# A change to a kernel

A Trainium2 kernel in raw Bass. Each change is traced through the code before it is run; then its result is given, and at the end why.

## The inputs

From the reference program:

~~~python
D_MODEL = 1024
BATCH = 1
SEQ = 128
DEPTH = 2
DEC_BATCH = 1
DEC_SEQ = 512
PAST_LEN = 128
GRID_W = 64
N_DIR = 2
N_ADA = 6
RMS_EPS = 1e-6
N_A_LAYERS = (DEPTH + 1) // 2
N_B_LAYERS = DEPTH // 2
A_HEADS = 8
A_DK = D_MODEL // 16
A_DV = D_MODEL // A_HEADS
A_CHUNK = 64
A_QK = A_HEADS * A_DK
A_V = A_HEADS * A_DV
A_COLS = 2 * A_QK + 2 * A_V + 2 * N_DIR * A_HEADS
B_HEAD_DIM = 64
B_HEADS = D_MODEL // B_HEAD_DIM
B_LORA_W = 64
B_LORA_A = 64
B_LORA_G = 128
B_DECAY_SCALE = 0.606531
B_LN_EPS = 64e-5
D_FF = 128 * ((8 * D_MODEL // 3 + 127) // 128)
N_EXPERTS = 8
TOP_K = 2
D_FF_EXPERT = D_FF // 2
kernel_name = 'bidir_mlstm_rwkv7_prefix_diffusion_step'
~~~

The reference program's inputs, by name, type and shape:

~~~text
x_prompt: float32 [1, 128, 1024]
x_sample: float32 [1, 512, 1024]
state_mlstm_C: float32 [1, 1, 2, 8, 64, 128]
state_mlstm_n: float32 [1, 1, 2, 8, 64]
state_mlstm_m: float32 [1, 1, 2, 8]
state_rwkv_S: float32 [1, 1, 2, 16, 64, 64]
c: float32 [1, 1024]
c_ctx: float32 [1024]
w_ada: float32 [2, 1024, 6144]
b_ada: float32 [2, 6144]
g_norm1: float32 [2, 1024]
g_norm2: float32 [2, 1024]
w_m_in: float32 [1, 1024, 3104]
b_m_in: float32 [1, 3104]
g_m_head: float32 [1, 1024]
w_m_out: float32 [1, 1024, 1024]
mu_rwkv: float32 [1, 6, 1024]
w_rkv: float32 [1, 3, 1024, 1024]
w_decay0: float32 [1, 2, 1024]
w_decay1: float32 [1, 2, 1024, 64]
w_decay2: float32 [1, 2, 64, 1024]
w_iclr0: float32 [1, 2, 1024]
w_iclr1: float32 [1, 2, 1024, 64]
w_iclr2: float32 [1, 2, 64, 1024]
w_gate1: float32 [1, 1024, 128]
w_gate2: float32 [1, 128, 1024]
k_k: float32 [1, 1024]
k_a: float32 [1, 1024]
r_k: float32 [1, 16, 64]
g_ln_x: float32 [1, 1024]
b_ln_x: float32 [1, 1024]
w_rwkv_out: float32 [1, 1024, 1024]
w_ff_gu: float32 [1, 1024, 5632]
w_ff_down: float32 [1, 2816, 1024]
w_router: float32 [1, 1024, 8]
b_router: float32 [1, 8]
w_exp_gu: float32 [1, 8, 1024, 2816]
w_exp_down: float32 [1, 8, 1408, 1024]
g_final: float32 [1024]
~~~

## The kernel

This version passes the check below. Parts that the changes do not touch are left out, as marked.

~~~python
from contextlib import ExitStack
import numpy as np
import concourse.bass as bass
from concourse import mybir
F32 = mybir.dt.float32
ALU = mybir.AluOpType
ACT = mybir.ActivationFunctionType
AX = mybir.AxisListType
P = 128
D = 1024
KT = D // P
LAT, CTX = 512, 128
# ... lines 13 to 16 left out
AH, DK, DV = 8, 64, 128
CH = TOK // P
BH, HD = 16, 64
# ... lines 20 to 22 left out
DFF = 2816
FT = DFF // P
NE = 8
ET = DFF // 2 // P
IN_TILES = 26
CAP = 192
# ... lines 29 to 34 stand in the diff
_at = 0
for _name, _w in (("ident", 128), ("ones", 128), ("headones", 128), ("headmean", 128), ("center", 128),
# ... lines 37 to 41 left out
VEC = {}
# ... lines 43 to 48 left out
N_VEC = _at
class Steps:
    def __init__(self, sem, names):
        self.sem, self.names, self.at = sem, names, {n: k + 1 for k, n in enumerate(names)}
        assert len(self.at) == len(names)
# ... lines 54 to 58 left out
    def wait(self, eng, name, lap=0):
        eng.wait_ge(self.sem, lap * len(self.names) + self.at[name])
# ... lines 61 to 157 left out
def build(nc, A):
    with ExitStack() as ctx:
# ... lines 160 to 166 left out
        vec = sb("vec", [P, N_VEC])
        wrouter = sb("wrouter", [P, KT, NE])
        scond = sb("scond", [P, KT, 32])
# ... lines 170 to 174 left out
        NA = 34560
        arena = sb("arena", [P, NA])
        PS = ctx.enter_context(nc.psum_tensor("PS", [P, 8, 512], F32))
        psf = PS[:].rearrange("p b n -> p (b n)")
        def cst(name, rows=slice(0, P)):
            a, w = CONST[name]
            return const[rows, a:a + w]
# ... lines 182 to 212 left out
        r.at = vaug_at + ADA_SLOTS * KT * 256 + 2 * 256
# ... lines 214 to 242 left out
        ada_region = arena[:, vaug_at:vaug_at + ADA_SLOTS * KT * 256 + 2 * 256]
# ... lines 244 to 249 stand in the diff
        hid_f = r(FT, TOK)
        sums_at = r.at
        ff_t = [r(KT // 2, HT) for _ in range(3)]
# ... lines 253 to 258 stand in the diff
        S1d, S2d, S4d = (r(FT // 2, P) for _ in range(3))
# ... lines 260 to 264 left out
        MA = r(UNITS, 2, HD)
        kbt_at = r.at
        KBt = r(UNITS, 2, HD)
        la_at = r.at
        LA = r(UNITS, 2, HD)
# ... lines 270 to 272 left out
        QM = r(UNITS, 2, HD)
        St = r(UNITS, HD)
        rkv1 = r(3, TOK)
        split = r.at
# ... lines 277 to 305 left out
        def eyes(i):
            return cst("eye64").unsqueeze(1).unsqueeze(1).to_broadcast([P, 2, len(PAIRS[i][0]), HD])
# ... lines 308 to 314 left out
        assert r.at <= split, (r.at, split)
        rkv_t = blocks(arena[:, r.at:], 3)
        assert r.at + 3 * KT // 2 * HT <= split + 3 * TOK
        r = Region()
        hn2 = r(KT, TOK)
        rout_t, rout_u = blocks(arena[:, 10 * TOK:], 3), rows4(arena[:, 16 * TOK:])
# ... lines 321 to 327 left out
        routed = r.at
# ... lines 329 to 331 left out
        r.at = routed
# ... lines 333 to 336 left out
        xe = r(KT, CAP)
# ... lines 338 to 343 stand in the diff
        slots_in, placed = sem("slots_in"), sem("placed")
# ... lines 345 to 348 left out
        ada_slab_ready = [sem(f"ada_slab_ready{k}") for k in range(ADA_SLOTS)]
        ada_slab1_ready = sem("ada_slab1_ready")
        ada_used, ada_copied, ada_t, ada_done = sem("ada_used"), sem("ada_copied"), sem("ada_t"), sem("ada_done")
# ... lines 352 to 354 left out
        norm_sq, norm_sum, norm_std = sem("norm_sq"), sem("norm_sum"), sem("norm_std")
# ... lines 356 to 373 left out
        mpe, mact, mdve, mpool = (Steps(sem(f"mlstm_{n}"), s) for n, s in zip(("pe", "act", "dve", "pool"), mlstm_steps()))
# ... lines 375 to 390 left out
        zeroed = sem("zeroed")
# ... lines 392 to 409 left out
        base, after = {}, []
        for name, slab_tiles in (("ada", [2] * 48), ("in", [2] * 13), ("mout", [2] * 4), ("ff", [2] * FT), ("ffd", [1] * 8),
                                 ("rkv", [2] * 12), ("lora", [2, 1]), ("rout", [2] * 4), ("moe", [2] * 15 * NE)):
            base[name] = after[-1] if after else 0
# ... lines 414 to 420 stand in the diff
            eng.wait_ge(slab_ready[n % RING], 16 * (n // RING + 1))
# ... lines 422 to 433 left out
        def ffd_slab(n):
            return ring[:, (FFD0 + n) % RING, :].rearrange("p (a kt n) -> p a kt n", a=2, kt=FT // 2)
# ... lines 436 to 439 left out
        def stream(sp, dram, first, count, width):
            n0 = slab_n["sp"]
            def load(k, slot):
                src = dram[k + first] if isinstance(k, int) else dram[bass.ds(k + first, 1)].rearrange("a p n -> p (a n)")
                sp.dma_start(ring[:, slot, 0:width], src).then_inc(slab_ready[slot], 16)
            need = lambda n: after[n - RING] if n >= RING else 0
            k = 0
            while k < count:
                rest = (count - k) // RING
                step = {need(n0 + k + RING * i + u) - need(n0 + k + RING * (i - 1) + u)
                        for i in range(1, rest) for u in range(RING)}
                if rest > 1 and len(step) == 1 and need(n0 + k) > 0:
                    grow = step.pop()
                    with sp.Fori(0, rest) as i:
                        for u in range(RING):
                            sp.wait_ge(tiles_done, i * grow + need(n0 + k + u))
                            load(i * RING + (k + u), (n0 + k + u) % RING)
                    k += rest * RING
                else:
                    if need(n0 + k):
                        sp.wait_ge(tiles_done, need(n0 + k))
                    load(k, (n0 + k) % RING)
                    k += 1
            slab_n["sp"] += count
# ... lines 464 to 473 left out
        def mm_tile(pe, a, w, src, kt_n, last_wait=None, each=None):
            for kt in range(kt_n):
# ... lines 476 to 479 left out
                for lo, hi in HALVES:
                    m = pe.matmul(acc(a)[:, lo:hi], w(kt), src(kt, lo, hi), start=kt == 0, stop=kt == kt_n - 1)
# ... lines 482 to 484 left out
        def _(sp):
            k8 = A["k8"]
            W8 = KT * 256
            def ada_load(g):
# ... lines 489 to 494 stand in the diff
            sp.dma_start(x[:], A["x"]).then_inc(loaded, 16)
# ... lines 496 to 502 left out
            sp.wait_ge(ada_used, 1)
            ada_load(2)
            sp.dma_start(wrouter[:], A["wrouter"]).then_inc(wrouter_in, 16)
            for k in range(IN_SLABS):
                if k + RING < IN_SLABS:
# ... lines 508 to 514 stand in the diff
            mdve.wait(sp, "m11")
            sp.dma_start(A["m_out"][0:32], gf[0:32, TOK - 1:TOK], allow_slow_non_contiguous=True).then_inc(out_done, 16)
# ... lines 517 to 519 left out
            in_dve.wait(sp, "C22", IN_SLABS - 1)
            in_act.wait(sp, "c1", IN_SLABS - 1)
# ... lines 522 to 532 stand in the diff
            stream(sp, k8, 99, 2, W8)
            sp.wait_ge(zero_stored, 16 * 4)
# ... lines 535 to 552 left out
            for j in range(KT):
# ... lines 554 to 556 left out
                else:
                    last_dve.wait(sp, "yg", KT - 2)
                    stream(sp, k8, 101, 1, W8)
# ... lines 560 to 562 left out
                if j + 2 < KT:
                    rkv_load(j + 2)
# ... lines 565 to 571 stand in the diff
                for k in range(per):
                    slot = (n0 + k) % RING
                    sp.wait_ge(tiles_done, e * 30 + after[n0 + k - RING])
                    if k < ET:
                        src = k8[bass.ds(e * ET + (105 + k), 1)].rearrange("a p n -> p (a n)")
                        w = W8
                    else:
                        src = A["exd"][bass.ds(e * 4 + (k - ET), 1)].rearrange("a p n -> p (a n)")
                        w = SLAB
                    sp.dma_start(ring[:, slot, 0:w], src).then_inc(slab_ready[slot], 16)
# ... lines 582 to 586 left out
        def _(pool):
            pool.wait_ge(loaded, 32)
            mpool.done(pool.memset(glow[0:64], 1.0), "ones")
            for d in range(2):
                rows = slice(32 * d, 32 * d + 32)
                heads = cst("ident")[rows, 32 * d:32 * d + AH].unsqueeze(2).to_broadcast([32, AH, 64])
# ... lines 593 to 596 left out
            def one_hot_rows(d):
                rows = cst("ident")[bot, 64 + d * 32:64 + d * 32 + AH]
                return pool.tensor_copy(ng[bot, d], rows.unsqueeze(2).to_broadcast([64, AH, P]))
            def spread(n):
                d, c = MGRP[n]
                pick = cst("ident")[0:64, d * 32:d * 32 + AH].unsqueeze(2).to_broadcast([64, AH, P])
                return pool.tensor_tensor(ng[0:64, d], pick, negG[0:64, c * P:(c + 1) * P].unsqueeze(1).to_broadcast([64, AH, P]), ALU.mult)
            def weigh_k(n):
                d, c = MGRP[n]
                return pool.tensor_tensor(kw[:, n % 2].rearrange("p (h k) -> p h k", h=AH), ktok[:, c].rearrange("p (h k) -> p h k", h=AH),
                                          colw[:, c, 0, d * 32:d * 32 + AH].unsqueeze(2).to_broadcast([P, AH, DK]), ALU.mult)
# ... lines 608 to 614 left out
            mpool.wait(pool, "hot1")
            mdve.wait(pool, "negG")
# ... lines 617 to 623 stand in the diff
            mdve.wait(pool, "cols1")
            mdve.wait(pool, "T14")
            mpool.done(weigh_k(0), "kw0")
            mpool.done(weigh_k(1), "kw1")
            for u in range(NU):
# ... lines 629 to 640 left out
                if hf == 0 and n - 2 in SECOND:
                    mact.wait(pool, f"rs{n - 2}")
                    hh = rows_of_heads(n - 2)
                    mpool.done(pool.tensor_tensor(hh, hh, ms[:, MGRP[n - 2][1]].unsqueeze(2).to_broadcast([P, AH, DV]), ALU.mult), f"hn{n - 2}")
            mdve.wait(pool, f"h{NU - 1}")
            mpool.done(add_back(NU - 1), f"add{NU - 1}")
            zeros = arena[:, NA - 3 * D:NA]
            pool.wait_ge(norm_std, 2)
            pool.memset(zeros, 0.0).then_inc(zeroed, 1)
            pool.wait_ge(zeroed, 1)
            for q in range(NE * CAP // (3 * P)):
                pool.dma_start(A["rows"].rearrange("(q p a) n -> q p (a n)", p=P, a=3)[q], zeros).then_inc(zero_stored, 16)
            pool.wait_ge(zero_stored, 16 * 4)
            for j in range(KT):
                off = lambda lv, n: cst("off")[:, OFF[lv] * HD:(OFF[lv] + 1) * HD].unsqueeze(1).to_broadcast([P, n, HD])
                off2 = cst("off")[:, 0:HD].unsqueeze(1).unsqueeze(1)
# ... lines 657 to 659 left out
                for i in range(3):
                    gram_dve.wait(pool, f"GB{i}", j)
                    masks.done(pool.tensor_tensor(of_pair(LTm[:, 0], i), of_pair(LA[:, :, 0], i), off2.to_broadcast([P, 2, len(PAIRS[i][0]), HD]), ALU.mult), f"off2{i}")
# ... lines 663 to 676 left out
            with pool.If(1 - dense):
                def rows(k, c):
                    return bass.IndirectOffsetOnAxis(ap=rows_i[:, k * CH + c:k * CH + c + 1].bitcast(mybir.dt.uint32), axis=0)
# ... lines 680 to 689 left out
        def _(pe):
# ... lines 691 to 702 left out
            def ada_group(group, bank):
                slab = ada_slab1 if group == 1 else ada_slab
                for q in range(4):
                    if group == 1:
                        pe.wait_ge(ada_slab1_ready, 64)
                    else:
                        pe.wait_ge(ada_slab_ready[q], 16 * max(group, 1))
                for kt in range(KT):
                    for q in range(4):
                        m = pe.matmul(PS[32 * q:32 * q + 32, bank, 0:256], scond[:, kt, :], slab[q][:, kt, :], start=kt == 0, stop=kt == KT - 1)
                m.then_inc(ada_used, 1)
            def ada_columns(group, bank):
                pe.wait_ge(ada_copied, group + 1)
# ... lines 716 to 721 stand in the diff
            ada_columns(1, 3)
# ... lines 723 to 730 left out
            def one_of_seven(name, k, n, src, tok, sums, each=None):
# ... lines 732 to 739 left out
                rhs = {"P1": src[:, 0:4, LO], "P2": src[:, 4:8, LO], "P3": src[:, 4:8, HI], "P5": tok[0], "P4": tok[2],
                       "P6": tok[1], "P7": src[:, 0:4, HI]}[name]
# ... lines 742 to 753 left out
            def normed(n, name, first):
                at = {"P1": 0, "P2": 4}.get(name)
                if not first or at is None:
                    return None
                return lambda i: pe.wait_ge(norm_done, 16 * n + 2 * (at + i) + 2)
# ... lines 759 to 765 left out
            for k in range(IN_SLABS):
                in_slab(k)
                g = ada_after(k)
                if g:
                    if g > 2:
                        pe.wait_ge(ada_done, g - 1)
# ... lines 772 to 784 stand in the diff
                src = (ws_r, gi)[kind]
                m = pe.transpose(PS[:, 6 + n // 8, (n % 8) * 64:(n % 8) * 64 + 64], src[0:64, c * P:(c + 1) * P],
                                 cst("ident", slice(0, 64))[:, 0:64])
# ... lines 788 to 799 left out
            for n, (c, kind) in enumerate(VK):
                if n >= 4:
                    (mdve if VK[n - 4][1] == "k" else mact).wait(pe, f"T{n - 4}")
                src = {"v0": v_[:, 0:4], "v1": v_[:, 4:8], "k": k_}[kind]
                for t in range(4):
                    m = pe.transpose(PS[:, n % 4, t * P:(t + 1) * P], src[:, t, c * P:(c + 1) * P], cst("ident"))
# ... lines 806 to 873 left out
            for k, n in enumerate(SECOND):
# ... lines 875 to 882 left out
                for h in range(AH):
                    m = pe.transpose(psf[:, (k % 3) * 1024 + h * P:(k % 3) * 1024 + (h + 1) * P], hs_t[:, c, h * DV:(h + 1) * DV], cst("ident"))
                mpe.done(m, f"hT{n}")
            mdve.wait(pe, "mo9")
            for k in range(4):
# ... lines 888 to 894 stand in the diff
                    if k == 0:
# ... lines 896 to 901 stand in the diff
            def ffd_bank_free(p, name):
                i = 7 * p + PRODUCTS.index(name) - 6
                if i < 0:
                    ffg_dve.wait(pe, KEPT_BY[SEVEN[7 + i]], FT - 1)
# ... lines 906 to 909 left out
            for p in range(4):
                w1, w2, first = ffd_slab(2 * p), ffd_slab(2 * p + 1), p == 0
                slab_wait(pe, FFD0 + 2 * p)
                if first:
                    ffg_dve.wait(pe, "h0", FT - 2)
                ffd_bank_free(p, "P1")
                ffd_pe.done(product(ffd_bank(p, "P1"), w1[:, 0], hid_pair[:, :, 0, LO], half_k), "P1")
                if first:
                    ffg_dve.wait(pe, "h0", FT - 1)
# ... lines 919 to 1226 left out
                    ro_pe.done(one_of_seven(name, k, RO0 + k, gk, rout_t, ro_sums), name)
# ... lines 1228 to 1233 stand in the diff
                for lo, hi in HALVES:
                    m = pe.matmul(psf[0:NE, lo:hi], wrouter[:, kt, :], hn2[:, kt, lo:hi], start=kt == 0, stop=kt == KT - 1)
            m.then_inc(logits_rows, 1)
            def token_major(n):
# ... lines 1238 to 1240 left out
                for t in range(4):
                    m = pe.transpose(PS[:, 3 + n % 5, t * P:(t + 1) * P], hn2[:, half * 4 + t, c * P:(c + 1) * P], cst("ident"))
                m.then_inc(hnt_t, 1)
            token_major(0)
            pe.wait_ge(logits_copied, 1)
            for c in range(CH):
                m = pe.transpose(PS[:, 2, c * NE:(c + 1) * NE], logit_rows[0:NE, c * P:(c + 1) * P], cst("ident", slice(0, NE))[:, 0:NE])
            m.then_inc(logits_full, 1)
            for n in range(1, 5):
                token_major(n)
            pe.wait_ge(onehot_ready, 1)
            oh = one_hot.rearrange("p c e -> p (c e)")
            pe.matmul(PS[:, 0, 0:CH * NE], cst("strict0"), oh, start=True, stop=False)
            for back in range(1, CH):
                pe.matmul(PS[:, 0, back * NE:CH * NE], cst("ones"), oh[:, 0:(CH - back) * NE], start=False, stop=back == CH - 1)
# ... lines 1256 to 1261 stand in the diff
            pe.wait_ge(placed, 1)
            for i in range(4):
                for t in range(2):
                    kt = 2 * i + t
                    for c in range(CH):
                        m = pe.matmul(PS[:, (1, 2, 6, 7)[i], t * 256:t * 256 + CAP], hnt[:, c, kt * P:(kt + 1) * P], place[:, c],
# ... lines 1268 to 1273 stand in the diff
                pe.wait_ge(hnt_ready, 2 * CH)
                pe.wait_ge(comb_ready, 1)
                for e in range(NE):
                    pe.wait_ge(free["cb"], e + 1)
                    for c in range(CH):
                        m = pe.matmul(acc(e % 3)[:, c * P:(c + 1) * P], comb_w[:, c, e:e + 1].to_broadcast([P, P]), cst("ident"),
# ... lines 1280 to 1317 left out
            with pe.Else():
# ... lines 1319 to 1358 left out
                with pe.Fori(1, NE) as e:
                    pe.wait_ge(xg_in, e * 32 + 32)
                    for i in range(4):
                        if i == 2:
                            pe.wait_ge(yo_dve, e * 2 + 2)
                        for t in range(2):
                            b0 = t * 256
# ... lines 1366 to 1378 left out
                for c in range(CH):
                    pe.wait_ge(combine, 2 * c + 2)
                    for half in range(2):
                        if c > 1:
                            pe.wait_ge(outs_used, 2 * (c - 2) + half + 1)
                        for t in range(4):
                            m = pe.transpose(out_bank(c, half)[:, t], hnt[:, c, (4 * half + t) * P:(4 * half + t + 1) * P], cst("ident"))
# ... lines 1386 to 1390 left out
        def _(act):
            def norm_a(n, buf, done=None, at=0):
                for kt in range(KT):
                    if done:
                        act.wait_ge(done, at + kt + 1)
                    act.activation(buf[:, kt], x[:, kt], ACT.Square).then_inc(norm_sq, 1)
                norm_root(n)
            def norm_root(n):
# ... lines 1399 to 1401 left out
                act.activation(rstd[:], rstd[:], ACT.Exp, scale=-0.5).then_inc(norm_std, 1)
            act.wait_ge(vec_in, 16)
            act.wait_ge(cond_zero, 1)
            act.activation(scond[:, :, 0:2], vcol("cond", 0, 2 * KT).rearrange("p (a b) -> p a b", b=2), ACT.Silu).then_inc(cond_ready, 1)
            act.wait_ge(loaded, 32)
            norm_a(0, hn)
            def copy_rows(group, bank):
                act.wait_ge(ada_used, group + 1)
                if group > 1:
                    act.wait_ge(ada_t, group - 1)
# ... lines 1412 to 1417 stand in the diff
                    for s, (lo, hi) in enumerate(HALVES):
# ... lines 1419 to 1445 left out
            def finish_in(k):
                for n in (2 * k, 2 * k + 1):
                    in_dve.wait(act, "C22" if n % 2 else "C12", k)
                    if n < 18:
                        act.activation(z[:, n], z[:, n], ACT.Copy, scale=DK ** -0.5).then_inc(in_fin, 1)
# ... lines 1451 to 1496 left out
            def residual_laps(n, buf, pe_steps, act_steps, dve_steps, u, tiles):
                for k in range(4):
# ... lines 1499 to 1501 left out
                    act_steps.done(act.activation(u[0], seven_bank(k, "P1"), ACT.Copy), "c1")
# ... lines 1503 to 1507 left out
            norm_root(1)
# ... lines 1509 to 1514 stand in the diff
                if k:
                    ffg_dve.wait(act, "U2", k - 1)
                ffg_act.done(act.activation(ff_u[0], seven_bank(k, "P1"), ACT.Copy), "c1")
# ... lines 1518 to 1521 left out
            for p in range(4):
# ... lines 1523 to 1525 left out
                ffd_act.done(act.activation(c1d, ffd_bank(p, "P1"), ACT.Copy), "c1")
# ... lines 1527 to 1537 left out
            for k in range(12):
# ... lines 1539 to 1541 left out
                rk_act.done(act.activation(rkv_u[0], seven_bank(k, "P1"), ACT.Copy), "c1")
# ... lines 1543 to 1579 left out
            def piece(j, n):
# ... lines 1581 to 1587 left out
                if kind == "V":
                    dst, src = Vt.rearrange("p (k r) n -> p r k n", r=2), PS[:, b:b + 2, 0:5 * HD].rearrange("p r (k n) -> p r k n", k=5)
                elif kind == "KB":
                    dst, src = of_pair(merged(KBt), i), bank_pair(b, i, P)
                else:
                    dst, src = of_pair(QM[:, :, int(kind == "MV")], i), bank_pair(b, i, HD)
# ... lines 1594 to 1622 left out
            for j in range(KT):
# ... lines 1624 to 1645 left out
                for i in range(3):
                    post_pe.wait(act, f"WU{i}", j)
                    post_act.done(act.activation(of_pair(merged(WU), i), bank_pair(2 * i, i, P), ACT.Copy, scale=-1.0), f"WU{i}")
# ... lines 1649 to 1664 left out
                    if nxt and n < len(PIECES):
                        piece(j + 1, n)
# ... lines 1667 to 1672 stand in the diff
            act.wait_ge(exp_in, 1)
            act.activation(e12, e12, ACT.Exp).then_inc(exp_done, 1)
            act.wait_ge(routes_ready, 1)
            dense = act.value_load(rows_i[0:1, 2 * CH:2 * CH + 1], min_val=0, max_val=1)
            with act.If(dense):
                credit(act, free["cb"], 3)
                for e in range(NE):
                    act.wait_ge(cb_full, e + 1)
                    act.activation(cb[:, e], acc(e % 3), ACT.Copy).then_inc(free["cb"], 1)
# ... lines 1682 to 1686 left out
            with act.Else():
                def rows_of(e, lo, hi):
                    if isinstance(e, int):
                        return A["rows"][e * CAP + lo:e * CAP + hi]
                    return A["rows"][bass.ds(e * CAP + lo, hi - lo)]
# ... lines 1692 to 1697 left out
                def expert(e, last):
                    for i in (0, 2):
                        act.wait_ge(xg_t, e * 4 + (i + 1))
                        src = PS[:, (1, 2, 6, 7)[i], :].rearrange("p (t n) -> p t n", t=2)[:, :, 0:CAP]
                        act.activation(xe[:, 2 * i:2 * i + 2], src, ACT.Copy).then_inc(xe_act, 1)
# ... lines 1703 to 1706 left out
                    for f in range(ET):
                        tile_done(act, "moe", e * 30 + (2 * f + 1))
                        act.activation(sge[:, f % 4], PS[:, f % 4, 0:CAP], ACT.Silu).then_inc(gate_done, 1)
                    for o in range(4):
                        tile_done(act, "moe", e * 30 + (2 * ET + 2 * o))
                        act.activation(yf[:, 2 * o], PS[:, 4, 0:CAP], ACT.Copy).then_inc(yf_act, 1)
                    for half in range(2):
# ... lines 1714 to 1716 left out
                        act.activation(yo[:, 0, half * 512:half * 512 + 512], PS[:, 4 + half, :], ACT.Copy).then_inc(yo_act, 1)
# ... lines 1718 to 1725 left out
                def first_row(c):
                    act.wait_ge(gathered[c], 32)
                    act.activation(hnt[:, c], hnt[:, c], ACT.Copy, scale=p1[:, c:c + 1]).then_inc(weighted, 1)
# ... lines 1729 to 1745 left out
        def _(dve):
# ... lines 1747 to 1756 left out
            def norm_v(n, buf):
                dve.wait_ge(norm_std, n + 1)
                for kt in range(KT):
                    dve.tensor_tensor(buf[:, kt], x[:, kt], rstd[:], ALU.mult).then_inc(norm_x, 1)
            dve.memset(scond[:].rearrange("p a b -> p (a b)"), 0.0).then_inc(cond_zero, 1)
# ... lines 1762 to 1861 left out
                    add_square(n, buf, 6)
# ... lines 1863 to 1874 stand in the diff
                link(dve.tensor_scalar(gs[:, la, w], mods[:, la, 3 * w + 1], 1.0, None, ALU.add))
                link(dve.tensor_tensor(gs[:, la, w], gs[:, la, w], g.unsqueeze(2).to_broadcast([P, KT, 2]), ALU.mult))
            for g in range(2):
                ada_columns(g, 2 + g)
            dve.wait_ge(ada_done, 2)
# ... lines 1880 to 1886 left out
            def gated_add(a, t, layer, kind):
                for s, (lo, hi) in enumerate(HALVES):
                    xs = x[:, t, lo:hi] if isinstance(t, int) else x[:, bass.ds(t, 1), lo:hi].rearrange("p a n -> p (a n)")
                    if isinstance(t, int):
                        ga = mods[:, layer, kind, t, s:s + 1]
                    else:
                        ga = mods[:].rearrange("p l k t s -> p (l k t s)")[:, bass.ds(t * 2 + ((layer * NADA + kind) * KT * 2 + s), 1)]
# ... lines 1894 to 1915 left out
            def gate_sums():
# ... lines 1917 to 1922 left out
                mdve.done(dve.tensor_tensor_scan(b_row[Z0], mr[Z0, 0:TOK], gf[Z0], 0.0, ALU.mult, ALU.add), "b0")
# ... lines 1924 to 1927 left out
            def gate_rows():
# ... lines 1929 to 1939 left out
                mp = mprev.unsqueeze(2)
# ... lines 1941 to 1945 left out
                mdve.done(dve.tensor_copy(gend.unsqueeze(2)[Z0], gch[Z0, :, P - 1:P]), "mprev5")
                mdve.done(dve.tensor_copy(gend.unsqueeze(2)[Z1], gch[Z1, :, 0:1]), "gend0")
                mdve.wait(dve, "gend0")
                mdve.done(dve.tensor_tensor(dec[R], mprev[R], gend[R], ALU.add), "gend1")
            in_pair(1, gate_sums)
# ... lines 1951 to 1957 stand in the diff
            cw = colw.rearrange("p c k r -> p (c k r)")
# ... lines 1959 to 1980 left out
            def masked_sum(u):
# ... lines 1982 to 1985 left out
                mdve.done(dve.tensor_tensor(Wt[:, u % 3], PS[:, 0, :].rearrange("p (i n) -> p i n", i=4),
                                            cst(f"neg{d}").unsqueeze(1).to_broadcast([P, 4, P]), ALU.add), f"mask{u}")
# ... lines 1988 to 2043 left out
            mdve.done(dve.tensor_tensor(rows_of_heads(9), rows_of_heads(9), ms[:, MGRP[9][1]].unsqueeze(2).to_broadcast([P, AH, DV]), ALU.mult), "hn9")
# ... lines 2045 to 2076 left out
            for k in range(FT):
# ... lines 2078 to 2081 left out
                if k + 1 < FT:
# ... lines 2083 to 2085 left out
                other_blocks(k, gate_f, hid_f[:, k], ff_u, ffg_pe, ffg_dve)
                for n, part in enumerate((LO, HI)):
# ... lines 2088 to 2093 stand in the diff
                fdt.done(dve.tensor_tensor(T1d[:, a:b], b12, b11, ALU.subtract), f"T1{g}")
                fdt.wait(dve, f"T1{g}")
# ... lines 2096 to 2099 left out
            bank = lambda name: ffd_bank(p, name)
            for p in range(4):
# ... lines 2102 to 2110 left out
                done("C11", add_gated(m1, 0, bank("P2"), 0, 5))
# ... lines 2112 to 2115 left out
                done("U2", dve.tensor_tensor(U2d, bank("P6"), c1d, ALU.add))
# ... lines 2117 to 2119 left out
                done("U3", dve.tensor_tensor(U3d, bank("P7"), U2d, ALU.add))
# ... lines 2121 to 2195 left out
            def log_decay(j, d):
# ... lines 2197 to 2203 left out
                src = T9 if d else T5
# ... lines 2205 to 2247 left out
            def piece(j, n):
# ... lines 2249 to 2254 left out
                src, dst = bank_pair(piece_bank(n), i, P), of_pair(merged(MA if kind == "GK" else LA), i)
# ... lines 2256 to 2282 left out
            for j in range(KT):
# ... lines 2284 to 2302 left out
                for i in range(3):
                    post_pe.wait(dve, f"PR{i}", j)
                    src = bank_pair((6, 0, 6)[i], i, P)
# ... lines 2306 to 2340 left out
            link(dve.tensor_tensor(lg, PS[:, 2, 0:CH * NE].rearrange("p (c e) -> p c e", c=CH),
                                   br.unsqueeze(1).to_broadcast([P, CH, NE]), ALU.add))
            wide_ = lambda a: a.unsqueeze(2).to_broadcast([P, CH, NE])
            def top(src, mx, oh):
                link(dve.tensor_reduce(mx, src, AX.X, ALU.max))
                link(dve.tensor_tensor(eq, src, wide_(mx), ALU.is_equal))
# ... lines 2347 to 2371 left out
            dve.wait_ge(slots_in, 16)
# ... lines 2373 to 2378 stand in the diff
            link(dve.tensor_tensor(p2, e12, p1, ALU.mult))
            dve.wait_ge(routes_ready, 1)
            dense = dve.value_load(rows_i[0:1, 2 * CH:2 * CH + 1], min_val=0, max_val=1)
            with dve.If(dense):
# ... lines 2383 to 2386 left out
                with dve.Fori(0, NE) as e:
                    for f in range(ET):
# ... lines 2389 to 2392 left out
                        dve.tensor_tensor(hid[:, f], hid[:, f], cb[:, bass.ds(e, 1)].rearrange("p a n -> p (a n)"),
# ... lines 2394 to 2400 left out
                dve.wait_ge(norm_std, 5)
# ... lines 2402 to 2407 left out
            with dve.Else():
                dve.sem_inc(pair_used, 1)
                credit(dve, yo_dve, 2)
                with dve.Fori(0, NE) as e:
                    for i in (1, 3):
                        dve.wait_ge(xg_t, e * 4 + (i + 1))
                        src = PS[:, (1, 2, 6, 7)[i], :].rearrange("p (t n) -> p t n", t=2)[:, :, 0:CAP]
                        dve.tensor_copy(xe[:, 2 * i:2 * i + 2], src).then_inc(xe_dve, 1)
                    for f in range(ET):
                        tile_done(dve, "moe", e * 30 + (2 * f + 1))
                        dve.wait_ge(gate_done, e * ET + (f + 1))
                        dve.tensor_tensor(hide[:, f], sge[:, f % 4], PS[:, f % 4, CAP:2 * CAP], ALU.mult).then_inc(pair_used, 1)
# ... lines 2420 to 2465 left out
def constants():
# ... lines 2467 to 2489 left out
    s = np.ones(IN_TILES)
# ... lines 2491 to 2494 left out
    put("code", np.arange(NE, 0, -1))
    return c
def slab8(w):
    n = w.shape[1] // 256
    return w.reshape(KT, P, n, 256).transpose(2, 1, 0, 3).reshape(n, P, KT * 256)
def feat(v):
    return v.reshape(-1, P).T
def layout(i):
    a = {k: np.asarray(v) for k, v in i.items()}
    out = {}
    xs = np.concatenate([a["x_sample"][0], a["x_prompt"][0]])
    out["x"] = np.ascontiguousarray(xs.T.reshape(KT, P, TOK).transpose(1, 0, 2))
    win, bin_ = a["w_m_in"][0], a["b_m_in"][0]
    wi, bi = np.zeros((D, IN_TILES * P), np.float32), np.zeros(IN_TILES * P, np.float32)
    wi[:, 2 * P:], bi[2 * P:] = win[:, :3072], bin_[:3072]
    for kind in range(2):
        for d in range(2):
            src = 3072 + kind * 16 + d * AH
            dst = kind * P + d * 32
            wi[:, dst:dst + AH], bi[dst:dst + AH] = win[:, src:src + AH], bin_[src:src + AH]
    gu = a["w_ff_gu"][0].reshape(D, 2, FT, P).transpose(0, 2, 1, 3).reshape(D, 2 * DFF)
    rkv = a["w_rkv"][0].transpose(1, 0, 2).reshape(D, 12 * 256)
    lo = np.zeros((D, 512), np.float32)
    lo[:, 0:64], lo[:, 64:128] = a["w_decay1"][0, 0], a["w_decay1"][0, 1]
# ... lines 2519 to 2525 stand in the diff
    out["wrouter"] = np.ascontiguousarray(a["w_router"][0].reshape(KT, P, NE).transpose(1, 0, 2))
    l2 = np.stack([a["w_decay2"][0].reshape(P, D), a["w_iclr2"][0].reshape(P, D), a["w_gate2"][0]])
    out["l2"] = np.ascontiguousarray(l2.reshape(3, P, KT, P).transpose(2, 1, 0, 3))
    C0 = np.concatenate([a["state_mlstm_C"][0, 0], a["state_mlstm_n"][0, 0][..., None]], -1)
    out["C0"] = np.ascontiguousarray(C0.reshape(2, 4, 2, DK, DV + 1).transpose(2, 3, 0, 1, 4).reshape(P, 2, 4 * (DV + 1)))
    S = a["state_rwkv_S"][0, 0].reshape(2, KT, 2, HD, HD)
    S0 = np.ascontiguousarray(S.transpose(1, 2, 4, 0, 3).reshape(KT, P, 2, HD))
    out["S0"] = S0
    v = np.zeros((P, N_VEC), np.float32)
    def put(name, val):
        at, w = VEC[name]
        v[:, at:at + w] = val
    put("cond", np.stack([feat(a["c"][0]), feat(a["c_ctx"])], -1).reshape(P, 2 * KT))
# ... lines 2539 to 2544 left out
    at = VEC["m0"][0]
    v[0:AH, at], v[32:32 + AH, at] = a["state_mlstm_m"][0, 0, 0], a["state_mlstm_m"][0, 0, 1]
    out["vec"] = v
    out["const"] = constants()
    out["slots"] = np.ascontiguousarray(np.broadcast_to(np.arange(CAP, dtype=np.float32), (P, CAP)))
    return out
OUTS = {"y": (P, KT, TOK), "C_out": (P, 2, 4 * (DV + 1)), "m_out": (64, 1), "S_out": (KT, P, 2, HD)}
def restore(r):
    y = r["y"].transpose(1, 0, 2).reshape(D, TOK).T
    C = r["C_out"].reshape(2, DK, 2, 4, DV + 1).transpose(2, 3, 0, 1, 4).reshape(2, AH, DK, DV + 1)
    m = r["m_out"][:, 0].reshape(2, 32)[:, :AH]
    S = r["S_out"].reshape(KT, 2, HD, 2, HD).transpose(3, 0, 1, 4, 2)
# ... lines 2557 to 2559 left out
def declare(nc, arrays):
    A = {n: nc.dram_tensor(f"in_{n}", a.shape, F32, kind="ExternalInput").ap() for n, a in arrays.items()}
    A.update({n: nc.dram_tensor(n, s, F32, kind="ExternalOutput").ap() for n, s in OUTS.items()})
    A["rows"] = nc.dram_tensor("expert_rows", (NE * CAP, D), F32, kind="Internal").ap()
    A["rkv_s"] = nc.dram_tensor("rkv_s", (KT, P, 3, TOK), F32, kind="Internal").ap()
# ... lines 2565 to 2573 left out
~~~

## The check

Each version is built for the chip and then run in the instruction-level simulator with its race detector on. The run must end, and the outputs must be finite and agree with the reference within bounds. A version can fail by a data race, a semaphore race, a deadlock, NaN or inf, wrong values, a read of memory that it has not written, or a refusal by the build. The simulator fills memory that was never written with NaN and refuses most reads of bytes that still belong to an earlier tile.

## Change 1, to the kernel above

~~~diff
--- before.py
+++ after.py
@@ -29,6 +29,9 @@
 RING = 3
 ADA_SLOTS = 4
 IN_SLABS = 13
+EARLY = (0, 1, 2, 3, 4, 6, 7, 9, 10)
+LATE = (5, 8, 11)
+GROUPS = EARLY + LATE
 SLAB = 22 * P
 NEG = -1e30
 CONST = {}
@@ -244,6 +247,13 @@
         slab_of = lambda a, k: a[:, k * KT * 256:(k + 1) * KT * 256].rearrange("p (kt n) -> p kt n", kt=KT)
         ada_slab = [slab_of(ada_region, k) for k in range(ADA_SLOTS)]
         ada_slab1 = [slab_of(z[:, 13:26].rearrange("p a b -> p (a b)"), k) for k in range(ADA_SLOTS)]
+        late_at = {9: (25472, 27520, 29568, 31616), 10: (10240, 12288, 14336, 23040), 11: (12288, 14336, 16384, 18432)}
+        SPLIT_KT, split_at = 5, 33664
+        def late_tile(group, q, kt):
+            at = late_at[group][q] + kt * 256
+            if group == 10 and q == 3 and kt >= SPLIT_KT:
+                at = split_at + (kt - SPLIT_KT) * 256
+            return arena[:, at:at + 256]
         ada_rows = ada_region[:, ADA_SLOTS * KT * 256:][:, 0:2 * 256].rearrange("p (g n) -> p g n", g=2)
         r = Region()
         hn_f = r(KT, TOK)
@@ -253,6 +263,9 @@
         ff_u = [r(HT) for _ in range(4)]
         ff_s4 = r(4 * P)
         gate_f = r(TOK)
+        late_rows = {9: hid_f[:, FT - 2, 0:256], 10: hid_f[:, FT - 1, 0:256]}
+        late_bank = {9: PS[:, 7, 256:512], 10: PS[:, 6, 0:256], 11: PS[:, 1, 256:512]}
+        late_turned = {9: PS[:, 7, 0:256], 10: PS[:, 6, 256:512], 11: PS[:, 0, 256:512]}
         hid_pair = hid_f.rearrange("p (i a) n -> p i a n", a=2)
         r.at = sums_at
         T1d, T2d, T4d = (r(FT // 2, HT) for _ in range(3))
@@ -338,6 +351,7 @@
         hide = r(ET, CAP)
         yf = r(KT, CAP)
         sge = r(4, CAP)
+        late_rows[11] = sge.rearrange("p a b -> p (a b)")[:, 0:256]
         slots, place, where0 = r(CAP), r(CH, CAP), r(CH)
         rows_i = sb("rows_i", [P, 2 * CH + 1], mybir.dt.int32)
         vec_in, loaded, wrouter_in = sem("vec_in"), sem("loaded"), sem("wrouter_in")
@@ -414,7 +428,7 @@
             for t in slab_tiles:
                 after.append((after[-1] if after else 0) + t)
         def ada_after(k):
-            return None if k % 6 == 5 or k >= 12 else 2 + k // 6 * 5 + k % 6
+            return None if k % 6 == 5 or k >= 8 else 2 + k // 6 * 5 + k % 6
         IN0, MO0, FF0 = 48, 48 + IN_SLABS, 48 + IN_SLABS + 4
         FFD0, RK0, RO0 = FF0 + FT, FF0 + FT + 8, FF0 + FT + 8 + 12 + 2
         def slab_wait(eng, n):
@@ -489,6 +503,13 @@
                 for q in range(ADA_SLOTS):
                     slab, ready = (ada_slab1[q], ada_slab1_ready) if g == 1 else (ada_slab[q], ada_slab_ready[q])
                     sp.dma_start(slab.rearrange("p kt n -> p (kt n)"), k8[4 * g + q]).then_inc(ready, 16)
+            def late_load(g):
+                for q in range(ADA_SLOTS):
+                    a, whole = late_at[g][q], (g, q) != (10, 3)
+                    n = W8 if whole else SPLIT_KT * 256
+                    sp.dma_start(arena[:, a:a + n], k8[4 * g + q][:, 0:n]).then_inc(ada_slab_ready[q], 16)
+                    if not whole:
+                        sp.dma_start(arena[:, split_at:split_at + W8 - n], k8[4 * g + q][:, n:]).then_inc(ada_slab_ready[q], 16)
             def in_load(k):
                 sp.dma_start(ring[:, k % RING, 0:W8], k8[48 + k]).then_inc(slab_ready[k % RING], 16)
             sp.dma_start(vec[:], A["vec"]).then_inc(vec_in, 16)
@@ -508,7 +529,7 @@
                     tile_done(sp, "in", 2 * k + 1)
                     in_load(k + RING)
                 g = ada_after(k)
-                if g and g + 1 < 12:
+                if g and g + 1 < len(EARLY):
                     sp.wait_ge(ada_used, g + 1)
                     ada_load(g + 1)
             slab_n["sp"] += 48 + 13
@@ -522,11 +543,15 @@
             sp.dma_start(x[:], A["x"]).then_inc(x_back, 16)
             mpe.wait(sp, f"C{NU - 1}")
             mpool.wait(sp, f"add{NU - 1}")
-            stream(sp, k8, 61, 4, W8)
+            stream(sp, k8, 61, 3, W8)
             mdve.wait(sp, f"C{NU - 1}")
             sp.dma_start(A["C_out"], Cst[:, :, 1, :]).then_inc(out_done, 16)
+            mdve.wait(sp, "hn9")
+            late_load(9)
             sp.wait_ge(out_done, 48)
             credit(sp, states_out, 1)
+            late_load(10)
+            stream(sp, k8, 64, 1, W8)
             stream(sp, k8, 65, 22, W8)
             stream(sp, A["ffd"], 0, 8, SLAB)
             stream(sp, k8, 87, 12, W8)
@@ -565,7 +590,9 @@
             sp.wait_ge(st_out, 16 * KT)
             last_dve.wait(sp, "yg", KT - 1)
             sp.dma_start(slots, A["slots"]).then_inc(slots_in, 16)
-            stream(sp, k8, 102, 3, W8)
+            stream(sp, k8, 102, 2, W8)
+            late_load(11)
+            stream(sp, k8, 104, 1, W8)
             with sp.Fori(0, NE) as e:
                 n0 = slab_n["sp"]
                 per = 15
@@ -617,7 +644,7 @@
             mpool.done(spread(0), "ng0")
             mpool.done(spread(1), "ng1")
             mpool.wait(pool, "ng1")
-            pool.wait_ge(ada_used, 12)
+            pool.wait_ge(ada_used, len(EARLY))
             mpool.done(pool.memset(vaug[:, :, :, DV:DV + 1], 1.0), "vones")
             mpe.wait(pool, "T14")
             mpool.done(pool.memset(Cst[:, :, 1, :], 0.0), "czero")
@@ -716,6 +743,18 @@
                 for h in range(2):
                     m = pe.transpose(PS[:, bank, h * P:(h + 1) * P], ada_rows[:, group % 2, h * P:(h + 1) * P], cst("ident"))
                 m.then_inc(ada_t, 1)
+            def late_group(group):
+                for q in range(4):
+                    pe.wait_ge(ada_slab_ready[q], 16 * (group + (q == 3 and group > 9)))
+                for kt in range(KT):
+                    for q in range(4):
+                        m = pe.matmul(late_bank[group][32 * q:32 * q + 32], scond[:, kt, :], late_tile(group, q, kt), start=kt == 0, stop=kt == KT - 1)
+                m.then_inc(ada_used, 1)
+            def late_columns(group):
+                pe.wait_ge(ada_copied, group + 1)
+                for h in range(2):
+                    m = pe.transpose(late_turned[group][:, h * P:(h + 1) * P], late_rows[group][:, h * P:(h + 1) * P], cst("ident"))
+                m.then_inc(ada_t, 1)
             ada_group(0, 0)
             ada_group(1, 1)
             ada_columns(0, 2)
@@ -772,13 +811,13 @@
                         ada_columns(g - 1, 7)
                         pe.wait_ge(ada_copied, g)
                     ada_group(g, 6)
-            pe.wait_ge(ada_done, 11)
-            ada_columns(11, 7)
+            pe.wait_ge(ada_done, len(EARLY) - 1)
+            ada_columns(len(EARLY) - 1, 7)
             slab_n["pe"] += 48 + 13
             in_act.wait(pe, "c1", IN_SLABS - 1)
             in_dve.wait(pe, "C22", IN_SLABS - 1)
             pe.wait_ge(in_fin, 4)
-            pe.wait_ge(ada_done, 12)
+            pe.wait_ge(ada_done, len(EARLY))
             mact.wait(pe, "dec")
             for n in range(10):
                 c, kind = n // 2, n % 2
@@ -888,7 +927,10 @@
                 for name in SEVEN[2:] if k == 0 else SEVEN:
                     mout_product(k, name)
             slab_n["pe"] += 4
+            late_group(9)
             norm(1)
+            pe.wait_ge(norm_std, 2)
+            late_group(10)
             for k in range(FT):
                 for name in SEVEN:
                     bank_free(k, name, ffg_act, ffg_dve, KEPT_BY)
@@ -896,6 +938,9 @@
                         tokens_wait(name, ffg_tok)
                     m = one_of_seven(name, k, FF0 + k, hn_f, ff_t, ffg_sums, normed(1, name, k == 0))
                     ffg_pe.done(m, name)
+                if k == 1:
+                    late_columns(9)
+                    late_columns(10)
             slab_n["pe"] += FT
             half_k = FT // 2
             part_of = lambda i: next(g for g, (a, b) in enumerate(FFD_PARTS) if a <= i < b)
@@ -1228,6 +1273,7 @@
             slab_n["pe"] += 4
             norm(3)
             ro_dve.wait(pe, "m2", 3)
+            late_group(11)
             pe.wait_ge(wrouter_in, 16)
             for kt in range(KT):
                 pe.wait_ge(norm_done, 48 + 2 * kt + 2)
@@ -1256,6 +1302,7 @@
             for c in range(CH):
                 m = pe.matmul(PS[:, 1, 0:NE], cst("ones"), one_hot[:, c], start=c == 0, stop=c == CH - 1)
             m.then_inc(counted, 1)
+            late_columns(11)
             for n in range(5, 2 * CH):
                 token_major(n)
             pe.wait_ge(hnt_ready, 2 * CH)
@@ -1268,6 +1315,7 @@
                                       start=c == 0, stop=c == CH - 1)
                 m.then_inc(xg_t, 1)
             n0 = slab_n["pe"]
+            pe.wait_ge(ada_done, len(GROUPS))
             pe.wait_ge(routes_ready, 1)
             dense = pe.value_load(rows_i[0:1, 2 * CH:2 * CH + 1], min_val=0, max_val=1)
             with pe.If(dense):
@@ -1412,6 +1460,9 @@
                 act.activation(ada_rows[:, group % 2], PS[:, bank, 0:256], ACT.Copy).then_inc(ada_copied, 1)
             copy_rows(0, 0)
             copy_rows(1, 1)
+            def copy_late(group):
+                act.wait_ge(ada_used, group + 1)
+                act.activation(late_rows[group], late_bank[group], ACT.Copy).then_inc(ada_copied, 1)
             def norm_b(n, buf, layer, which):
                 for kt in range(KT):
                     act.wait_ge(norm_x, 8 * n + kt + 1)
@@ -1509,6 +1560,8 @@
             act.wait_ge(states_out, 1)
             act.wait_ge(mods_ready, 2)
             norm_b(1, hn_f, 0, 1)
+            copy_late(9)
+            copy_late(10)
             halves = (slice(0, HT), slice(HT, TOK))
             for k in range(FT):
                 ffg_pe.wait(act, "P1", k)
@@ -1667,6 +1720,7 @@
             residual_laps(3, hn2, ro_pe, ro_act, ro_dve, rout_u, rout_tiles)
             norm_root(3)
             norm_b(3, hn2, 1, 1)
+            copy_late(11)
             for n in range(2 * CH):
                 act.wait_ge(hnt_t, n + 1)
                 act.activation(hnt[:, n // 2, (n % 2) * 512:(n % 2) * 512 + 512], PS[:, 3 + n % 5, :], ACT.Copy).then_inc(hnt_ready, 1)
@@ -1863,12 +1917,12 @@
             norm_v(0, hn)
             sums_ahead(IN0, 0, in_pe, in_sums)
             mf = mods[:].rearrange("p l k t s -> p (l k t) s")
-            def ada_columns(group, bank):
+            def ada_columns(group, bank=None):
                 dve.wait_ge(ada_t, group + 1)
-                src = PS[:, bank, 0:256].rearrange("p (h q r) -> p q h r", h=2, q=4)[:, :, :, 0:2]
+                src = (late_turned[group] if bank is None else PS[:, bank, 0:256]).rearrange("p (h q r) -> p q h r", h=2, q=4)[:, :, :, 0:2]
                 b0 = VEC["b_ada"][0]
-                out = mf[:, bass.ds(group * 8, 8), :].rearrange("p (q h) s -> p q h s", h=2)
-                b = vec[:, bass.ds(group * 8 + b0, 8)].rearrange("p (q h) -> p q h", h=2).unsqueeze(3).to_broadcast([P, 4, 2, 2])
+                out = mf[:, bass.ds(GROUPS[group] * 8, 8), :].rearrange("p (q h) s -> p q h s", h=2)
+                b = vec[:, bass.ds(GROUPS[group] * 8 + b0, 8)].rearrange("p (q h) -> p q h", h=2).unsqueeze(3).to_broadcast([P, 4, 2, 2])
                 dve.tensor_tensor(out, src, b, ALU.add).then_inc(ada_done, 1)
             def norm_scale(la, w):
                 g = vcol("gn1" if w == 0 else "gn2", la * KT, KT)
@@ -1951,7 +2005,7 @@
             in_pair(2, gate_rows)
             for k in range(3, IN_SLABS):
                 in_pair(k)
-            ada_columns(11, 7)
+            ada_columns(len(EARLY) - 1, 7)
             mact.wait(dve, "dec")
             mdve.done(dve.tensor_tensor(decx[R], cst("ident")[R, 0:64].unsqueeze(1).to_broadcast([64, CH, 64]),
                                         dec[R].unsqueeze(2).to_broadcast([64, CH, 64]), ALU.mult), "decx")
@@ -2088,6 +2142,10 @@
                     ffg_act.wait(dve, f"sg{n}", k)
                     ffg_dve.wait(dve, f"C2{n + 1}", k)
                     ffg_dve.done(dve.tensor_tensor(hid_f[:, k, part], hid_f[:, k, part], gate_f[:, part], ALU.mult), f"h{n}")
+                if k == 2:
+                    ada_columns(9)
+                    ada_columns(10)
+                    dve.wait_ge(ada_done, 11)
             ffg_dve.wait(dve, "h1", FT - 1)
             for g, (a, b) in enumerate(FFD_PARTS):
                 b11, b12, b21, b22 = (hid_pair[:, a:b, n // 2, (LO, HI)[n % 2]] for n in range(4))
@@ -2373,6 +2431,8 @@
             for c in range(CH):
                 i = dve.tensor_scalar(place[:, c], slots, where0[:, c:c + 1], None, ALU.is_equal)
             i.then_inc(placed, 1)
+            ada_columns(11)
+            dve.wait_ge(ada_done, 12)
             dve.wait_ge(exp_done, 1)
             link(dve.tensor_scalar(p1, e12, 1.0, None, ALU.add))
             link(dve.reciprocal(p1, p1))
@@ -2519,7 +2579,8 @@
     lo[:, 128:192], lo[:, 192:256] = a["w_iclr1"][0, 0], a["w_iclr1"][0, 1]
     lo[:, 256:384] = a["w_gate1"][0]
     eg = a["w_exp_gu"][0].reshape(NE, D, 2, ET, P).transpose(0, 1, 3, 2, 4).reshape(NE, D, 2 * ET * P)
-    out["k8"] = np.concatenate([slab8(a["w_ada"][0]), slab8(a["w_ada"][1]), slab8(wi), slab8(a["w_m_out"][0]), slab8(gu),
+    ada = np.concatenate([slab8(a["w_ada"][0]), slab8(a["w_ada"][1])])
+    out["k8"] = np.concatenate([ada[4 * np.array(GROUPS)[:, None] + np.arange(4)].reshape(48, P, KT * 256), slab8(wi), slab8(a["w_m_out"][0]), slab8(gu),
                                 slab8(rkv), slab8(lo), slab8(a["w_rwkv_out"][0])] + [slab8(eg[e]) for e in range(NE)])
     out["ffd"] = np.ascontiguousarray(a["w_ff_down"][0].reshape(FT // 2, 2, P, 4, 2, P)[:, :, :, :, ::-1].transpose(3, 4, 2, 1, 0, 5).reshape(8, P, SLAB))
     out["exd"] = np.ascontiguousarray(a["w_exp_down"][0].reshape(NE, ET, P, 4, 256).transpose(0, 3, 2, 1, 4).reshape(NE * 4, P, SLAB))
~~~

### Trace

1. The diff in order.
- Constants: EARLY (9 groups), LATE (5, 8, 11), GROUPS.
- Arena layout: `late_at`, `split_at = 33664`, `late_tile`.
- Rows and banks: `late_rows` in hid_f rows 20 and 21 and in `sge`; `late_bank` and `late_turned` in banks 7, 6, 1 and 0.
- `ada_after` cut off at k >= 8.
- SP: `late_load`, the limit `len(EARLY)`, late_load(9) and (10) around the `out_done` wait, slab 64 moved after them, late_load(11) before slab 104.
- Pool: the `ada_used` count goes from 12 to 9.
- PE: `late_group`, `late_columns`, their calls, and an `ada_done` wait before the branch.
- ACT: `copy_late` for 9, 10 and 11.
- DVE: `ada_columns` goes through GROUPS, with late calls after k == 2 and after `placed`.
- Host: the ada slabs in k8 are permuted.

2. Does the early count close? `ada_after` gives k=0..4 → 2..6, k=5 → None, k=6 → 7, k=7 → 8, and None from 8 on. With groups 0 and 1 that is nine. SP loads g+1 only below 9, so the last load is 8, at k=6 after `ada_used` 8. PE finishes with `ada_columns(8, 7)` after `ada_done` 8, and DVE calls the same. Pool waits for 9 uses, which all come from early groups. The counts agree; the ACT and DVE calls inside the in-laps are left out.

3. Is the permutation consistent? The host puts the four slabs of GROUPS[i] at k8[4*i..]. DVE stores index i at `GROUPS[group] * 8` and takes the bias from the same place. Index 9 is group 5 (layer 0, kind 5), 10 is group 8 (layer 1, kind 2), 11 is group 11 (layer 1, kind 5). `norm_scale` reads kinds 1 and 4, meaning groups 1, 4, 7 and 10, all early. The first printed use of kind 5 is `add_gated(m1, 0, bank("P2"), 0, 5)`, which follows DVE's wait for `ada_done` 11 at k == 2. The values line up.

4. Slab semaphore totals. Groups 0, 2..8 make eight loads per q, so 128. `late_load(9)` brings each to 144, and `late_group(9)` waits for 16*9 = 144. Group 10 brings q=0..2 to 160 and q=3, by two DMAs, to 176; the waits are 160 and 176. Group 11 brings them to 176 and 192, and the waits are 176 and 192. The totals are right, so no wait starves.

5. Can other increments meet the wait for 144? SP issues late_load(9), then `sp.wait_ge(out_done, 48)` and `credit(sp, states_out, 1)`, then late_load(10). `out_done` counts output stores; neither line waits for `ada_slab_ready` or for `ada_used` 10. Both loads increment the same `ada_slab_ready[q]`.

6. Could PE order be the missing guard? `late_group(9)` stands after the mout laps, and their last lap needs k8 slab 64. SP issues `stream(sp, k8, 64, 1, W8)` after late_load(10), so by the time PE reaches the wait for 144, group 10's DMAs have been issued. Nothing proves that group 9's have landed: slab 64 uses another semaphore, and the Trainium skill's DMA page says completion on one issuing engine is not FIFO. With q=0 at 128, for example, 12 increments from group 9 and 4 from group 10 give 144 while four engines of group 9 are still writing. The same page warns about two in-flight DMAs sharing one semaphore in this way. Slab 9's wait is ambiguous for all four q.

7. Does the older code give the same overlap? Early `ada_load(g + 1)` waits for `ada_used` g+1, so the preceding slab of that semaphore has been consumed. Groups 0 and 1, both in flight, use `ada_slab_ready` and the distinct `ada_slab1_ready`. The new pair drops that separation. For late_load(11), group 10's use lies far earlier: the rout slabs streamed before it need PE progress past `late_group(10)`. It is separate.

8. Memory of the late slabs. If hn_f starts at 0 (the region start is printed as `Region()`), hid_f covers 5120..19200 and group 10's 10240..16384 is rows 8 and up, not written by DVE until k = 8, after PE's FFN products. 23040..24320 coincides with ff_u; ACT writes ff_u[0] after ffg P1, later in PE order. Group 9 ends at 33664, and group 10's tail occupies 33664..34432.

9. Does anything else own the arena's end? `zeros = arena[:, NA - 3 * D:NA]` is 34560 - 3072 = 31488..34560. Group 9's q=3 (31616..33664) is inside, but Pool waits `norm_std` 2, which needs PE's `norm(1)` sums, placed after `late_group(9)`; that part closes.
Group 10's tail does not: PE waits `norm_std` 2 and then reads 33664..34432 for kt 5..7, while Pool waits the same `norm_std` 2 and memsets it. No line orders the two, nor Pool's memset against the arrival of the late_load(10) tail. This is a second fault, a data race.

10. Remaining places. `late_columns(9)` and (10) follow k == 1 on PE; ACT copies both before its FFN laps, and DVE takes them after k == 2. Row copies into hid_f 20 and 21 precede their final FFN rows. The banks lie in the halves that the FFN accumulators may leave free; the `acc` and `seven_bank` lines are left out. For group 11, `late_columns(11)` writes banks 0 and 1 columns 256..511 after the counting matmuls, while DVE may read columns 0..39 of bank 0 and 0..7 of bank 1. The Trainium skill's PSUM page makes this a collision if simultaneous; the DVE lines in between are partly left out, so it stays open.

11. Weighing. The two firm faults are the shared `ada_slab_ready[q]` with groups 9 and 10 both outstanding, and the `zeros` memset over group 10's tail. The semaphore one is met first in program time, at `late_group(9)`, before `norm(1)` lets Pool begin its memset. It is also independent of timing, since PE's position guarantees both loads have been issued. The forecast is a semaphore race, with the data race over 33664..34432 as the nearest alternative.

Verdict before the run: it fails with a semaphore race (chance of passing: 6 in 100).

### Result

The version failed with a data race.

~~~text
RaceCondition: Single-core race (core 0)
READ(arena) without proper synchronization with prior op WRITE(arena) which is Pool instruction #47, but this READ is only synchronized with Pool instructions through #46.
Prior Instruction I-666 :  PL Memset wait:S[norm_std]>=2 out=[dt.float32@arena_set+31488:[[34560, 128], [1, 3072]]] mode=Const constant=0  update:S[zeroed]++1
Current Instruction I-2692 :  PE Matmult out=[dt.float32@PS_set+396288:[[4096, 32], [1, 256]]] in=[dt.float32@arena_set+33664:[[34560, 128], [1, 256]], dt.float32@scond_set+160:[[256, 128], [1, 32]]] start_tensor_calc=False stop_tensor_calc=False tile_size=(128, 32) tile_position=(0, 96) 
~~~

## Trying a fix

Step 9 found it: Pool's memset I-666, after `norm_std` 2, writes from 31488; PE's I-2692 reads the `split_at` tail at 33664. The repair must order Pool after `late_group(10)`, whose increment brings `ada_used` to 11; waiting before the memset keeps the layout.

~~~diff
--- before.py
+++ after.py
@@ -674,4 +674,5 @@
             zeros = arena[:, NA - 3 * D:NA]
             pool.wait_ge(norm_std, 2)
+            pool.wait_ge(ada_used, len(EARLY) + 2)
             pool.memset(zeros, 0.0).then_inc(zeroed, 1)
             pool.wait_ge(zeroed, 1)
~~~

Nine early groups plus groups 9 and 10 make 11, so the memset follows every read of the tail and the DMAs behind those reads. Group 11's increment is later in PE order, so the wait is unambiguous. No printed line makes `late_group(10)` wait for the zeros, so no cycle shows. The main risk is a second fault behind the first, in the late PSUM columns or group 11's slabs, where neighbouring lines are left out. Chance of passing: 70 in 100.

The patched version failed with a data race.

~~~text
PsumBankConflict: PSUM bank conflict (core 0): Activation READ(PS) and the earlier PE WRITE(PS) both use PSUM bank 1, partitions 0-31, and nothing orders them: the earlier instruction is PE instruction #12217 and engine Activation is only synchronized with PE instructions through #12209. Two engines may not access one 2048-byte PSUM bank within the same 32-partition quadrant at the same time, reads included and whether or not their bytes overlap (here partitions 0-7 on PE and 0-127 on Activation): the bank is one single-ported RAM per partition and the hardware does not arbitrate. On trn2 the NEFF runs to completion and NRT reports TRAINIUM_NC_ERROR_TYPE_PSUM_COLLISION (NRT_EXEC_COMPLETED_WITH_ERR, code 1004), a colliding read can return corrupted data and a colliding Activation or DVE write is mostly dropped; measured for every pairing of a PE write, an Activation read or write and a DVE read or write in one block, clean across quadrants and across banks. Order the two with a semaphore wait, or put them on different banks. (neuron-cc's scheduler fences such pairs, in a pass concours
~~~

### A second try, on top of the first

The memset race is gone; a fault it hid now shows. Activation's read of bank 1 is likely `copy_late(11)`, taking columns 256..511. PE #12217, on partitions 0-7, fits the router matmuls into `psf[0:NE, lo:hi]`: 640 token columns run into bank 1. Activation is ordered only through #12209, likely the end of `late_group(11)`; `norm_done` does not cover the copy, which follows `norm_b(3, ...)`. The change put that call before the logits without a wait. PE must wait for `ada_copied` 12 there. The same slip stands at `late_columns(11)`: after `counted`, it writes bank 0 while DVE may read the counts. Ahead of the counting matmuls and after `logits_copied`, its transposes precede that read, and their columns 256..511 stay untouched. The message is cut after "concours".

~~~diff
--- before.py
+++ after.py
@@ -1276,4 +1276,5 @@
             ro_dve.wait(pe, "m2", 3)
             late_group(11)
+            pe.wait_ge(ada_copied, len(GROUPS))
             pe.wait_ge(wrouter_in, 16)
             for kt in range(KT):
@@ -1296,4 +1297,5 @@
             for n in range(1, 5):
                 token_major(n)
+            late_columns(11)
             pe.wait_ge(onehot_ready, 1)
             oh = one_hot.rearrange("p c e -> p (c e)")
@@ -1304,5 +1306,4 @@
                 m = pe.matmul(PS[:, 1, 0:NE], cst("ones"), one_hot[:, c], start=c == 0, stop=c == CH - 1)
             m.then_inc(counted, 1)
-            late_columns(11)
             for n in range(5, 2 * CH):
                 token_major(n)
~~~

Twelve copies make `ada_copied` 12, and ACT's last one needs only `late_group(11)` and the norm before it, so no printed line closes a cycle. The counting matmuls clear written-bits in bank 0, not the transposed data, and DVE reads those columns before PE passes `ada_done` 12. Left-out users of bank 0 or of `sge` remain the risk, so a pass is likely but not certain. Chance of passing: 77 in 100.

The patched version passed the check.

The passing run confirms both orderings on these inputs; it was not run on a chip. The patch cures both faults. Pool's memset now follows `late_group(10)`; the router matmuls, which waited for `norm_done` one `kt` at a time, now all wait until ACT is through `norm_b(3, ...)` and the copy. The printed message breaks off before ACT's instruction, so that its read is `copy_late(11)` is inferred from the bank and the program order; the move touches bank 0 only, so the wait on `ada_copied` is what removed the fault in bank 1. No run tested the move of `late_columns(11)` alone, and the DVE reads of the counts that it guards against are left out, so its need is a guess at those lines.

## Why change 1 failed

A write by one engine and an access by another to the same memory need a semaphore between them, as the Trainium skill's architecture page has it. A wait that releases both sides orders neither. Before the change, Pool had passed `pool.wait_ge(ada_used, 12)` well before the memset, so all ada slabs had been consumed by then. On a chip zeros could have replaced weights and given wrong `mods` (inferred, not run).

For PSUM the unit is the bank and the 32-partition quadrant, not the bytes: two engines that use disjoint columns of one bank in the same quadrant at the same time still collide, a read included. Before the change group 11 was turned right after the in-laps, in bank 7, and no ada row stood in bank 1 beside the router matmuls.

The trace in hindsight. Step 9 found the exact fault; step 11 then ranked it second and chose the semaphore. The memset pair needed no assumption about completion order: two engines, the same bytes, the same wait value, no edge between them.

Step 6 says that "Nothing proves that group 9's have landed". Its own slab 64 does. By the DMA page that it cites, a DMA's increment is a strongly ordered write, which lands only after every earlier write from that engine, across queues. Slab 64 covers 128 partitions and so runs on all 16 engines, and SP issues it after both late loads. PE needs its full count in the last mout lap, so both loads have landed before `late_group(9)`. The mix of 12 and 4 increments cannot be met there. The patched version keeps these loads and waits, and it passed. By the same slab, step 9 is wrong that nothing orders Pool's memset against the arrival of the `late_load(10)` tail: the tail has landed before PE reaches `norm(1)`, and `norm_std` 2 comes after that. Only PE's reads of the tail were unordered.

Step 10 misplaced a write: `late_columns(11)` writes only `late_turned[11]`, bank 0 columns 256..511. Bank 1 columns 256..511 are `late_bank[11]`, written earlier by `late_group(11)`. So the step missed that no printed line orders ACT's `copy_late(11)` against the router matmuls that follow, whose columns 512..639 lie in bank 1.

To carry over. When a change parks data in a region that another engine clears later, check that the clear waits for the last read of that data; a wait value that releases both the reader and the clear orders neither. Before calling a count that two DMAs feed ambiguous, look for an earlier wait on the same path that proves both have landed. In PSUM, make the same check by bank and quadrant, not by columns.
